# A change to a kernel

A Trainium2 kernel in raw Bass. Each change is traced through the code before it is run; then its result is given, and at the end why.

## The inputs

From the reference program:

~~~python
D_MODEL = 1024
BATCH = 1
SEQ = 512
DEPTH = 2
GRID_W = 64
CTX_LEN = 256
HEAD_DIM = 128
N_Q_HEADS = 4
N_KV_HEADS = 2
ATTN_WIDTH = N_Q_HEADS * HEAD_DIM
KV_WIDTH = N_KV_HEADS * HEAD_DIM
CONV_WIDTH = D_MODEL - ATTN_WIDTH
SHORT_CONV_K = 3
IN_PROJ_WIDTH = ATTN_WIDTH + 2 * KV_WIDTH + 3 * CONV_WIDTH
PROJ_SPLITS = (ATTN_WIDTH,
               ATTN_WIDTH + KV_WIDTH,
               ATTN_WIDTH + 2 * KV_WIDTH,
               ATTN_WIDTH + 2 * KV_WIDTH + CONV_WIDTH,
               ATTN_WIDTH + 2 * KV_WIDTH + 2 * CONV_WIDTH)
Q_BLOCK = 128
ROPE_THETA = 10000.0
POOL_WINDOWS = (2, 4, 8, 16)
N_POOL_GROUPS = len(POOL_WINDOWS)
POOL_GROUP = D_MODEL // N_POOL_GROUPS
D_FF = 2816
FFN_CONV_K = 3
N_MOD = 6
EPS = 1e-6
N_EVEN = (DEPTH + 1) // 2
N_ODD = DEPTH // 2
kernel_name = "hybrid_gqa_shortconv_pool_convglu_dit"
_drawn_inputs = setup_inputs
def setup_inputs(seed: int = 0) -> dict:
    key = jax.random.key(seed)
    ks = jax.random.split(key, 24)
    f32 = jnp.float32
    nrm = lambda k, shape, s: jax.random.normal(k, shape, f32) * s
    d = D_MODEL
    return {
        "x": nrm(ks[0], (BATCH, SEQ, d), 1.0),
        "c": nrm(ks[1], (BATCH, d), 1.0),
        "ctx": nrm(ks[2], (BATCH, CTX_LEN, d), 1.0),
        "c_ctx": nrm(ks[3], (d,), 1.0),
        "ada_w": nrm(ks[4], (DEPTH, d, N_MOD * d), 0.5 * d ** -0.5),
        "ada_b": nrm(ks[5], (DEPTH, N_MOD * d), 0.02),
        "mix_norm": 1.0 + nrm(ks[6], (DEPTH, d), 0.02),
        "ffn_norm": 1.0 + nrm(ks[7], (DEPTH, d), 0.02),
        "even_w_in": nrm(ks[8], (N_EVEN, d, IN_PROJ_WIDTH), d ** -0.5),
        "even_q_gain": 1.0 + nrm(ks[9], (N_EVEN, HEAD_DIM), 0.02),
        "even_k_gain": 1.0 + nrm(ks[10], (N_EVEN, HEAD_DIM), 0.02),
        "even_conv_w": nrm(ks[11], (N_EVEN, SHORT_CONV_K, CONV_WIDTH), SHORT_CONV_K ** -0.5),
        "even_w_out": nrm(ks[12], (N_EVEN, ATTN_WIDTH + CONV_WIDTH, d), (ATTN_WIDTH + CONV_WIDTH) ** -0.5),
        "odd_pool_w": nrm(ks[13], (N_ODD, N_POOL_GROUPS, POOL_GROUP, POOL_GROUP), POOL_GROUP ** -0.5),
        "odd_pool_scale": 1.0 + nrm(ks[14], (N_ODD, d), 0.02),
        "ffn_w_up": nrm(ks[15], (DEPTH, d, 2 * D_FF), d ** -0.5),
        "ffn_conv_w": nrm(ks[16], (DEPTH, FFN_CONV_K, D_FF), FFN_CONV_K ** -0.5),
        "ffn_conv_b": nrm(ks[17], (DEPTH, D_FF), 0.02),
        "ffn_w_down": nrm(ks[18], (DEPTH, D_FF, d), D_FF ** -0.5),
    }
def setup_inputs(seed=0):
    import zlib
    import numpy as np
    out = dict(_drawn_inputs(seed))
    spreads = {}
    factors = {'ctx': 7.528,
     'c_ctx': 2.768,
     'mix_norm': 5.342,
     'ffn_norm': 34.449,
     'even_q_gain': 64.0,
     'even_k_gain': 64.0,
     'odd_pool_scale': 64.0,
     'ffn_conv_b': 50.305}
    for name, (base, spread) in spreads.items():
        noise = np.random.default_rng([zlib.crc32(name.encode()), seed]).standard_normal(out[name].shape)
        drawn = base * np.exp(spread * noise) if base else spread * noise
        out[name] = __import__('jax').numpy.asarray(drawn.astype(out[name].dtype))
    for name, factor in factors.items():
        out[name] = (out[name] * factor).astype(out[name].dtype)
    return out
~~~

## The kernel

This version passes the check below. Parts that the changes do not touch are left out, as marked.

~~~python
import numpy as np
import concourse.bass as bass
from concourse import mybir
from contextlib import ExitStack
from typing import NamedTuple
P = 128
D, SEQ, CTX = 1024, 512, 256
KT = D // P
TT = SEQ // P
HQ, HKV, HD = 4, 2, 128
KEYS = CTX + SEQ
JT = KEYS // P
FF = 2816
FT = FF // P
PARTS = [(0, 8), (8, 8), (16, 6)]
WINDOWS = (2, 4, 8, 16)
PAD = 8
EPS = 1e-6
GRID_W = 64
THETA = 10000.0
W_IN_COLS = [0, 512, 768, 256, 1536, 2048, 1024, 1792, 2304, 1280]
OUT0 = 10
FFN_SLOTS = FT + 4 * len(PARTS)
FFN_N = [OUT0 + 4, OUT0 + 4 + FFN_SLOTS + 1]
POOL_N = OUT0 + 4 + FFN_SLOTS
N_SLOTS = FFN_N[1] + FFN_SLOTS
ADA_SLOTS = 8
ADA_RING = 3
W_BEFORE = [2, 3]
C_C, C_CC, C_ADAB, C_MIXN, C_FFNN, C_POOL, C_QG, C_KG, C_ECW = 0, 8, 16, 112, 128, 144, 152, 153, 154
C_ROWS = [128, 38, 88, 88]
SH1, SC1, G1, SH2, SC2, G2 = range(0, 48, 8)
def c_fcw(layer, tap):
    return 256 + 128 * layer + tap * FT
def c_fcb(layer):
    return 256 + 128 * layer + 3 * FT
def last_gen(n):
    if n == 0:
        return 6
    if n == 1:
        return 8
    return n + 8 if n < POOL_N else n + 11
def mixer_schedule():
    s = []
    attention = {}
    for h in range(HQ):
        t0 = 15 * h
        for q in range(4):
            attention.setdefault(t0 + 2 * q, []).append(("sc", h, q))
            attention.setdefault(t0 + 2 * q + 2, []).insert(0, ("pn", h, q))
        for j in range(JT):
            attention.setdefault(t0 + 9 + j, []).extend([("tr", h, j)] + ([("pv", h, j - 1)] if j else []))
        attention.setdefault(t0 + 15, []).extend([("pv", h, JT - 1), ("o", h)])
    head_tiles = {
        1: {2: [("st", 0)], 3: [("st", 1)], 5: [("rot", 0)], 6: [("rot", 1), ("qf", 0)], 7: [("qf", 1)]},
        2: {0: [("st", 2), ("st", 3)], 1: [("st", 4), ("qf", 2)], 3: [("rot", 3)], 4: [("rot", 4), ("qf", 3)],
            5: [("qf", 4)]},
        4: {0: [("st", 5)], 1: [("st", 6)], 5: [("rot", 5)], 6: [("rot", 6), ("qf", 5)], 7: [("qf", 6)]}}
    ada_steps = {(2, 0): 0, (3, 4): 1, (5, 0): 2, (6, 4): 3, (8, 0): 4, (9, 4): 5, (11, 4): 6, (13, 0): 7}
    conv = {5: ("cvc", 0), 6: ("cvb", 0), 8: ("cvc", 1), 9: ("cvb", 1)}
    for n in range(OUT0 + 4):
        for k in range(8):
            s.extend(attention.get(8 * (n - 3) + k, []))
            s.append(("mm", n, k))
            s.extend(head_tiles.get(n, {}).get(k, []))
            if (n, k) in ada_steps:
                s.append(("ada", ada_steps[n, k]))
            if n and k % 2 == 0:
                s.append(("sp", n + 1, k // 2))
        s.append(("ev", n))
        if n in conv:
            s.append(conv[n])
    return s
MIX = mixer_schedule()
T_USE = {u: i for i, u in enumerate(u for u in MIX if u[0] in ("ada", "tr") or u[0] in ("st", "rot") and u[1] >= 5)}
T_FFN0 = len(T_USE)
T_OUT = T_FFN0 + 12
T_READY = {u: i for i, u in enumerate(u for u in T_USE if u[0] != "ada")}
AUX_USE = {u: i + 3 for i, u in enumerate(u for u in MIX if u[0] in ("st", "rot") and u[1] < 5)}
AUX_NORM = [1] + [3 + len(AUX_USE) + 2 * i for i in range(3)]
SC_USE = {u: i for i, u in enumerate(u for u in MIX if u[0] == "sc")}
ROTS = [u for u in MIX if u[0] == "rot"]
ADA0 = 8
ADA1 = 12
BY_POOL = (6, 7)
POOL_ORDER = BY_POOL + tuple(range(6))
class Slot(NamedTuple):
    n: object
    r: int
    half: object
    g: object
    gr: int
    gh: object
START = [("tokens", 0), ("tokens", 1), ("ada", 0), ("tokens", 2), ("ada", 1), ("tokens", 3), ("ada", 2),
         ("tokens", 4), ("tokens", 5), ("ada", 3), ("ada", 4), ("ada", 5), ("ada", 6), ("ada", 7)]
def slot_at(n0, i=0, u=0):
    g0 = last_gen(n0)
    return Slot(n0 + u + 2 * i, (n0 + u) % 2, (n0 + u) // 2 + i, g0 + u + 2 * i, (g0 + u) % 2, (g0 + u) // 2 + i)
def build(nc, x, c, ctx, c_ctx, ada_w, ada_b, mix_norm, ffn_norm, w_in, q_gain, k_gain, conv_w, w_out,
          pool_w, pool_scale, w_up, fconv_w, fconv_b, w_down, ident_d, perm_d, rope_d, edge_counts_d, out):
    f32, f32r = mybir.dt.float32, mybir.dt.float32r
    ALU, ACT, AX = mybir.AluOpType, mybir.ActivationFunctionType, mybir.AxisListType
    with ExitStack() as stack:
        def sb(name, shape, dt=f32):
            return stack.enter_context(nc.sbuf_tensor(name, shape, dt))
        def sem(name):
            return stack.enter_context(nc.semaphore(name))
        xT = sb("xT", [P, KT, SEQ])
        a_hi, a_lo = sb("a_hi", [P, KT, SEQ], f32r), sb("a_lo", [P, KT, SEQ], f32r)
        h_hi, h_lo = sb("h_hi", [P, 10, SEQ], f32r), sb("h_lo", [P, 10, SEQ], f32r)
        QK = HQ * SEQ + HKV * KEYS
# ... lines 112 to 117 left out
        acc = sb("acc", [P, 2, SEQ])
# ... lines 119 to 121 left out
        ident, ones = sb("ident", [P, P]), sb("ones", [P, P])
        perm = gp[:, 0, 1:1 + P]
        col = sb("col", [P, 4 * P])
        mod = sb("mod", [P, 2, 48])
        modc = sb("modc", [P, 16])
        gain = sb("gain", [P, 5, KT])
        gainc = sb("gainc", [P, KT])
        silu_c = sb("silu_c", [P, 16])
        eps = sb("eps", [P, 1])
        cstat = sb("cstat", [P, 4])
        small = sb("small", [P, 16])
        inv4 = small[:, 12:16]
        red = small[:, 8:9]
        sm = small[:, 0:8].rearrange("p (q a) -> p q a", a=2)
        ctxa_hi = h_hi[:, 4:8, :].rearrange("p a (b t) -> p (a b) t", b=2)
        ctxa_lo = h_lo[:, 4:8, :].rearrange("p a (b t) -> p (a b) t", b=2)
        ctx_t = [cb[:, :, :].rearrange("p a (b t) -> p (a b) t", b=2),
                 tbl[:, 2:4, :].rearrange("p a (b t) -> p (a b) t", b=2)]
        stage = tmp[:, :, :].rearrange("p (a b) t -> p a (b t)", b=2)
        p_t = tmp[:, :, :].rearrange("p a t -> p (a t)").rearrange("p (q k) -> p q k", q=4)
        ss, inv_wide, sq, nt = tmp[:, 0, :], tmp[:, 1, :], tmp[:, 2:4, :], tmp[:, 4:6, :]
        ada_flat = ada_raw[:, :, :].rearrange("p a b -> p (a b)")
        WP = SEQ + 2 * PAD
# ... lines 145 to 150 left out
        pair = [stack.enter_context(nc.psum_tensor(f"pair{i}", [P, 2, SEQ], f32)) for i in range(2)]
        pS = stack.enter_context(nc.psum_tensor("pS", [P, 2, SEQ], f32))
        pT = stack.enter_context(nc.psum_tensor("pT", [P, SEQ], f32))
        pO = stack.enter_context(nc.psum_tensor("pO", [P, SEQ], f32))
# ... lines 155 to 164 left out
        ada_mm = sem("ada_mm")
        w_hi_done, w_split = sem("w_hi_done"), sem("w_split")
        w_quarter = sem("w_quarter")
        t_ready, t_read = sem("t_ready"), sem("t_read")
        aux_ready = sem("aux_ready")
        aux_read = [sem(f"aux_read{i}") for i in range(3)]
        prod_done = sem("prod_done")
        acc_done = sem("acc_done")
        ada_ready = sem("ada_ready")
        ada3_loaded, row_copied, ada_cols = sem("ada3_loaded"), sem("row_copied"), sem("ada_cols")
        silu_done, mods_done, gains_done = sem("silu_done"), sem("mods_done"), sem("gains_done")
        ctx_ss, ctx_std, ctx_scaled = sem("ctx_ss"), sem("ctx_std"), sem("ctx_scaled")
        ctxa_full, ctxa_half, ctxa_ready = sem("ctxa_full"), sem("ctxa_half"), sem("ctxa_ready")
        inv_ready = sem("inv_ready")
        sq_ready, ss_added = sem("sq_ready"), sem("ss_added")
        n_ready, a_half, a_ready = sem("n_ready"), sem("a_half"), sem("a_ready")
        pad_ready, pool_full = sem("pad_ready"), sem("pool_full")
        win_seq, win_summed = sem("win_seq"), sem("win_summed")
        qsq_ready, qn_ready, q_full, q_half, q_done = (
# ... lines 184 to 193 left out
        def aux_read_at(u):
            rows = [v + 1 for v in AUX_NORM]
            if u in rows:
                return n_ready, (rows.index(u) + 1) * KT
            return aux_read[u % 3], len([v for v in range(u % 3, u + 1, 3) if v not in rows])
        def aux_wait(eng, u):
            if u >= 3:
                eng.wait_ge(*aux_read_at(u - 3))
# ... lines 202 to 204 left out
        def bank_evacuated(g):
            return evac[g % 2], 2 * (g // 2)
        def pairs(eng, trips, body, unroll=False):
            if unroll:
                for i in range(trips):
                    body(i)
            else:
                with eng.Fori(0, trips) as i:
                    body(i)
        def bank_done(s, v):
            return evac[s.gr], 2 * s.gh + v + 1
        def apad(k):
            return apads[k % 2 + (2 if k in BY_POOL else 0)]
        def pooled(k):
            return sq[:, k % 2, :] if k in BY_POOL else gp[:, k % 2, 1:1 + SEQ]
        def window_sum(k, engine, places, link):
            src, lo_i, hi_i = apad(k), 0, WP
            for level in range(k // 2 + 1):
                left, right = (1, 0) if level == 0 else (2 ** (level - 1), 2 ** (level - 1))
                last = level == k // 2
                lo_i, hi_i = (PAD, PAD + SEQ) if last else (lo_i + left, hi_i - right)
                dst = pooled(k) if last else places[level % 2][:, lo_i:hi_i]
                ins = engine.tensor_tensor(dst, src[:, lo_i - left:hi_i - left], src[:, lo_i + right:hi_i + right],
                                           ALU.add)
                link(ins, last)
                src = places[level % 2]
        def edges(row):
            return row.rearrange("p (a t) -> p a t", t=8)[:, 0:SEQ // 8:SEQ // 8 - 1, :]
        def q_raw(i):
            return tmp[:, 2 * (i % 3), :] if i < 5 else tbl[:, 2, :] if i == 5 else cb[:, 0, :]
        def q_sq(i):
            return tmp[:, 2 * (i % 3) + 1, :] if i < 5 else tbl[:, 3, :] if i == 5 else cb[:, 1, :]
        def q_view(t, i):
            if i not in (2, 3, 4):
                h = i if i < 2 else i - 3
                return t[:, h * SEQ:(h + 1) * SEQ]
            keys = t[:, HQ * SEQ:].rearrange("p (h t) -> p h t", h=HKV)
            return keys[:, :, 0:CTX] if i == 2 else keys[:, i - 3, CTX:KEYS]
        def q_src(i):
            return q_raw(i).rearrange("p (h t) -> p h t", h=HKV) if i == 2 else q_raw(i)
        def stat_bank(unit):
            return aux[AUX_USE[unit] % 3] if unit in AUX_USE else pT[:, :]
        def stat_ready(unit):
            return (aux_ready, AUX_USE[unit] + 1) if unit in AUX_USE else (t_ready, T_READY[unit] + 1)
        def stat_read(unit):
            if unit in AUX_USE:
                return aux_read_at(AUX_USE[unit])
            return t_read, T_USE[unit] + 1
        final_tiles = tmp[:, 2:6, :]
        FINAL_N = N_SLOTS - 4
        block = stack.enter_context(nc.Block())
        @block.sync
        def _(sp):
            sp.dma_start(ident[:], ident_d).then_inc(const_loaded, 16)
            sp.wait_ge(rows_zero, 1)
            stage_rows = acc[:, 0, :].rearrange("p (a b) -> p a b", a=4)
            def rows(t, r, src):
                n = src.shape[0]
                sp.dma_start(stage_rows[r:r + n, t, :], src).then_inc(rows_loaded, 16)
                return r + n
            r = rows(0, 0, c.rearrange("a (k p) -> (a k) p", p=P))
# ... lines 266 to 277 left out
            def load(r, src):
                nk = src.shape[1]
                for k in (0, nk // 2):
                    sp.dma_start(w_raw[:, r, k * 256:(k + nk // 2) * 256].rearrange("p (k n) -> p k n", n=256),
                                 src[:, k:k + nk // 2, :]).then_inc(w_loaded[r], 16)
            for kind, i in START:
                if (kind, i) == ("ada", 4):
                    sp.wait_ge(set_up, 1)
                    sp.dma_start(perm, perm_d).then_inc(rope_loaded, 16)
                    sp.dma_start(tbl[:, 0:2, :], rope_d.rearrange("p (a t) -> p a t", a=2)).then_inc(rope_loaded, 16)
# ... lines 288 to 315 left out
                    def up(i):
                        for u in range(2):
                            s = slot_at(n0, i, u)
                            sp.wait_ge(w_split, s.n - 1)
                            for g in range(2):
                                sp.dma_start(w_raw[:, s.r, :].rearrange("p (k g n) -> p k g n", k=KT, g=2)[:, :, g, :],
                                             up_v[:, :, g, j0 + 2 * i + u, :]).then_inc(w_loaded[s.r], 16)
                    pairs(sp, nk // 2, up)
                    n0 += nk
                    def down(i):
                        for u in range(2):
                            s = slot_at(n0, i, u)
                            sp.wait_ge(w_split, s.n - 1)
                            load(s.r, down_v[:, j0:j0 + nk, 2 * i + u, :])
# ... lines 330 to 344 left out
        def _(pool):
            src0 = ada_w[0].rearrange("(k p) (b n) -> p k b n", p=P, n=512)
            src1 = ada_w[1].rearrange("(k p) (b n) -> p k b n", p=P, n=512)
            def chunk(src, col_block, q):
                pool.dma_start(ada_raw[:, q % 2, :].rearrange("p (k n) -> p k n", k=2),
                               src[:, 2 * q:2 * q + 2, col_block, :]).then_inc(ada_loaded[q % 2], 16)
            def ada_sum(b, src, col_block, next_src, next_block, first=False):
                for q in range(4):
# ... lines 353 to 363 left out
                    else:
                        for kk in range(2):
                            pool.wait_ge(acc_done, 7 * b + 2 * q - 1 + kk)
                            nc.gpsimd.tensor_tensor(acc[:, 0, :], acc[:, 0, :], w[:, kk], ALU.add)\
                                .then_inc(acc_done, 1)
                    if q < 2 or next_src is not None:
                        pool.wait_ge(acc_done, 7 * b + 2 * q + 1)
                        if q < 2:
                            chunk(src, col_block, q + 2)
                        else:
                            chunk(next_src, next_block, q - 2)
            def lo_by_pool(n):
                pool.wait_ge(w_split, n)
                pool.wait_ge(w_hi_done, n + 1)
                nc.gpsimd.tensor_tensor(w_lo[:, n % 2, :], w_raw[:, n % 2, :], w_hi[:, n % 2, :].bitcast(f32),
                                        ALU.subtract).then_inc(w_split, 1)
            pool.wait_ge(ada_mm, 8)
            chunk(src0, 4, 0)
            chunk(src0, 4, 1)
# ... lines 383 to 389 left out
            ada_sum(ADA0 + ADA1 - 1, src1, ADA1 - 1, None, None)
            pool.wait_ge(ada_ready, ADA0 + ADA1)
            steps = [0]
            def link(ins, last):
                if last:
                    ins.then_inc(win_summed, 1)
                else:
                    steps[0] += 1
                    ins.then_inc(win_seq, 1)
                    pool.wait_ge(win_seq, steps[0])
            for i, k in enumerate(BY_POOL):
                pool.wait_ge(pad_ready, i + 1)
                if i:
                    pool.wait_ge(win_summed, i)
                window_sum(k, nc.gpsimd, pool_win, link)
            lo_by_pool(POOL_N + 1)
            lo_by_pool(POOL_N + 2)
        @block.tensor
        def _(pe):
            def product(dst, lh, ll, rh, rl, start, stop):
                nc.tensor.matmul(dst, lh, rh, start=start, stop=False)
                nc.tensor.matmul(dst, lh, rl, start=False, stop=False)
                return nc.tensor.matmul(dst, ll, rh, start=False, stop=stop)
            def norm_stat(norm):
                u = AUX_NORM[norm]
                pe.wait_ge(ss_added, (norm + 1) * KT)
                aux_wait(pe, u)
                for i in range(TT):
                    ins = nc.tensor.matmul(aux[u % 3][:, i:i + 1], ss[:, i * P:(i + 1) * P], ones[:, 0:1],
                                           start=True, stop=True)
                ins.then_inc(aux_ready, 1)
            def norm_rows(norm):
                u = AUX_NORM[norm] + 1
                pe.wait_ge(inv_ready, norm + 1)
                aux_wait(pe, u)
                for i in range(TT):
                    ins = nc.tensor.transpose(aux[u % 3][:, i * P:(i + 1) * P], inv_wide[:, i * P:(i + 1) * P],
                                              ident[:])
                ins.then_inc(aux_ready, 1)
            def stat(u, rhs):
                aux_wait(pe, u)
                nc.tensor.matmul(aux[u % 3], ones[:], rhs, start=True, stop=True).then_inc(aux_ready, 1)
            def step(s, idx, k, nk, rhs_h, rhs_l, ready=None):
                if idx == 0:
                    pe.wait_ge(w_split, s.n + 1)
                    pe.wait_ge(evac[s.gr], 2 * s.gh)
                if ready is not None:
                    pe.wait_ge(*ready)
                for m in range(2):
                    at = k * 256 + m * P
                    ins = product(pair[s.gr][:, m, :], w_hi[:, s.r, at:at + P], w_lo[:, s.r, at:at + P],
                                  rhs_h, rhs_l, idx == 0, idx == nk - 1)
                if idx == nk - 1:
                    ins.then_inc(mm_done, 1)
# ... lines 444 to 449 left out
            def token_tile(i):
                pe.wait_ge(x_loaded[i % 3], 16 * (i // 3 + 1))
                if i >= TT:
                    pe.wait_ge(ctx_scaled, i - TT + 1)
                if i >= 2:
                    pe.wait_ge(*bank_evacuated(i))
                for kt in range(KT):
                    ins = nc.tensor.transpose(pair[i % 2][:, kt // 4, kt % 4 * P:(kt % 4 + 1) * P],
                                              stage[:, i % 3, kt * P:(kt + 1) * P], ident[:])
                ins.then_inc(mm_done, 1)
# ... lines 460 to 472 left out
            def ada_row_columns(b):
                pe.wait_ge(row_copied, b + 1)
                if b == 0:
                    pe.wait_ge(*aux_read_at(0))
                for i in range(4):
                    at = 2 * (4 * b + i)
                    ins = nc.tensor.transpose(aux[0][:, at:at + 2], acc[0:2, b % 2, i * P:(i + 1) * P],
                                              ident[0:2, 0:2])
                ins.then_inc(ada_cols, 1)
# ... lines 482 to 531 left out
                        ready = (cv_ready, kt - 3) if kt >= 4 else (o_read, kt + 1)
                    step(s, k, kt, KT, h_hi[:, kt, :], h_lo[:, kt, :], ready)
            def ada_reduce(b, use):
                pe.wait_ge(acc_done, 7 * b + 7)
                if isinstance(use, int) and use == 0:
                    pe.wait_ge(mods_done, 1)
                else:
                    pe.wait_ge(t_read, use)
                for i in range(4):
                    ins = nc.tensor.matmul(pT[:, i:i + 1], acc[:, 0, i * P:(i + 1) * P], ones[:, 0:1],
                                           start=True, stop=True)
                ins.then_inc(ada_ready, 1)
            for unit in MIX:
                kind = unit[0]
                if kind == "mm":
                    in_mm(unit[1], unit[2])
                elif kind == "ada":
                    ada_reduce(unit[1], T_USE[unit])
                elif kind == "st":
                    pe.wait_ge(qsq_ready, unit[1] + 1)
                    if unit in AUX_USE:
                        stat(AUX_USE[unit], q_sq(unit[1]))
                    else:
                        pe.wait_ge(t_read, T_USE[unit])
                        nc.tensor.matmul(pT[:, :], ones[:], q_sq(unit[1]), start=True, stop=True).then_inc(t_ready, 1)
                elif kind == "rot":
                    if unit == ROTS[0]:
                        pe.wait_ge(rope_loaded, 32)
                    pe.wait_ge(qn_ready, ROTS.index(unit) + 1)
                    if unit in AUX_USE:
                        aux_wait(pe, AUX_USE[unit])
                    else:
                        pe.wait_ge(t_read, T_USE[unit])
                    nc.tensor.matmul(stat_bank(unit), perm, q_raw(unit[1]), start=True, stop=True)\
                        .then_inc(stat_ready(unit)[0], 1)
# ... lines 567 to 602 left out
            def out_transposes(m):
                pe.wait_ge(*bank_done(slot_at(FINAL_N + m // 2), m % 2))
                pe.wait_ge(t_read, T_OUT + m)
                for b in range(TT):
                    ins = nc.tensor.transpose(pT[:, b * P:(b + 1) * P],
                                              final_tiles[:, m % 4, b * P:(b + 1) * P], ident[:])
                ins.then_inc(t_ready, 1)
# ... lines 610 to 613 left out
                    def up(i):
                        for u in range(2):
                            for k in range(KT):
                                step(slot_at(n0, i, u), k, k, KT, a_hi[:, k, :], a_lo[:, k, :],
                                     (a_ready, norm * KT + k + 1) if part == 0 and u == 0 else None)
                                if l == 0 and u == 1 and k == 4:
                                    ada_reduce(ADA0 + j0 // 2 + i, T_FFN0 + j0 // 2 + i)
# ... lines 621 to 624 left out
                    def down(i):
                        for u in range(2):
                            for k in range(nk):
                                step(slot_at(n0, i, u), k, k, nk, h_hi[:, k, :], h_lo[:, k, :],
                                     (h_ready, q0 + k + 1) if u == 0 else None)
                                if l == 0 and part == 2 and k == 4 and 2 * i + u == 3:
                                    ada_reduce(ADA0 + ADA1 - 1, T_OUT - 1)
                                if last and k == 3 and 2 * i + u > 0:
                                    for v in range(2):
                                        out_transposes(2 * (2 * i + u - 1) + v)
# ... lines 635 to 657 left out
        def _(act):
            def hi_of_slot(s):
                act.wait_ge(w_loaded[s.r], 32 * (W_BEFORE[s.r] + s.half + 2))
                act.wait_ge(mm_done, s.g + 1)
                nc.scalar.activation(w_hi[:, s.r, :], w_raw[:, s.r, :], ACT.Copy).then_inc(w_hi_done, 1)
            def hi_of_first(n):
                act.wait_ge(w_loaded[n], 32 * (W_BEFORE[n] + 1))
                nc.scalar.activation(w_hi[:, n, :], w_raw[:, n, :], ACT.Copy).then_inc(w_hi_done, 1)
            def hi_quarter(n, c):
                if c == 0:
                    act.wait_ge(w_loaded[n % 2], 32 * (W_BEFORE[n % 2] + n // 2 + 1))
                    act.wait_ge(mm_done, last_gen(n - 2) + 1)
                part = slice(c * 512, (c + 1) * 512)
                nc.scalar.activation(w_hi[:, n % 2, part], w_raw[:, n % 2, part], ACT.Copy)\
                    .then_inc(w_hi_done if c == 3 else w_quarter, 1)
            def square(norm, k, final):
                act.wait_ge(*final)
                f = norm * KT + k
                if f >= 2:
                    act.wait_ge(ss_added, f - 1)
                nc.scalar.activation(sq[:, k % 2, :], xT[:, k, :], ACT.Square).then_inc(sq_ready, 1)
            def norm_std(norm):
                u = AUX_NORM[norm]
                act.wait_ge(aux_ready, u + 1)
                nc.scalar.activation(inv4, aux[u % 3][:, 0:TT], ACT.Sqrt, bias=eps[:, 0:1], scale=1.0 / D)\
                    .then_inc(aux_read[u % 3], 1)
            def norm_tiles(norm, shift, ks):
                for k in ks:
                    act.wait_ge(n_ready, norm * KT + k + 1)
                    nc.scalar.activation(a_hi[:, k, :], nt[:, k % 2, :], ACT.Identity,
                                         bias=shift[:, k:k + 1]).then_inc(a_half, 1)
# ... lines 689 to 692 left out
            def tokens_out(i, dst):
                act.wait_ge(mm_done, i + 1)
                nc.scalar.activation(dst, pair[i % 2][:, 0, :].rearrange("p (k t) -> p k t", k=4), ACT.Copy)\
                    .then_inc(evac[i % 2], 1)
            def copy_rows(b):
                act.wait_ge(ada_mm, 2 * b + 2)
                if b >= 2:
                    act.wait_ge(ada_cols, b - 1)
                nc.scalar.activation(acc[0:2, b % 2, :], ada_row_bank[b % 2][0:2, :], ACT.Copy)\
                    .then_inc(row_copied, 1)
# ... lines 703 to 728 left out
            for k in range(KT):
                act.wait_ge(ctxa_full, k + 1)
                nc.scalar.activation(ctxa_hi[:, k, :], ctx_t[k // 4][:, k % 4, :], ACT.Copy).then_inc(ctxa_half, 1)
            def q_evac(i, g, b, n):
                act.wait_ge(mm_done, g + 1)
                if i >= 5:
                    act.wait_ge(ctxa_ready, KT)
                elif i >= 3:
                    act.wait_ge(q_done, i - 2)
                nc.scalar.activation(q_sq(i), pair[g % 2][:, b, :], ACT.Square).then_inc(qsq_ready, 1)
                nc.scalar.activation(q_raw(i), pair[g % 2][:, b, :], ACT.Copy).then_inc(evac[g % 2], n)
            def evac_in(n):
                s = slot_at(n)
                if n in (0, 3):
                    i = 0 if n == 0 else 5
                    q_evac(i, s.g, 0, 1)
                    q_evac(i + 1, s.g, 1, 1)
                elif n == 2:
                    for g, b, j in ((9, 0, 2), (9, 1, 4), (10, 0, 0)):
                        act.wait_ge(mm_done, g + 1)
                        nc.scalar.activation(v_hi[:, j:j + 2, :],
                                             pair[g % 2][:, b, :].rearrange("p (a n) -> p a n", a=2), ACT.Copy)\
                            .then_inc(v_half, 1)
                elif n == 1:
                    q_evac(2, 8, 0, 2)
                    q_evac(3, 7, 0, 1)
                    q_evac(4, 7, 1, 1)
                elif n in (4, 7):
                    act.wait_ge(mm_done, s.g + 1)
                    if n == 4:
                        act.wait_ge(q_done, 7)
                    for v in range(2):
                        nc.scalar.activation(tbl[:, 2 + v, :], pair[s.gr][:, v, :], ACT.Copy).then_inc(evac[s.gr], 1)
                elif n >= OUT0:
                    for v in range(2):
                        square(1, 2 * (n - OUT0) + v, bank_done(s, v))
            for unit in MIX:
# ... lines 766 to 774 left out
                elif kind == "qf":
                    i = unit[1]
                    act.wait_ge(q_full, i + 1)
                    nc.scalar.activation(q_view(qk_hi, i), q_src(i), ACT.Copy).then_inc(q_half, 1)
                elif kind == "sc":
# ... lines 780 to 786 left out
                elif kind == "tr":
                    _, h, j = unit
                    act.wait_ge(t_ready, T_READY[unit] + 1)
                    if h * JT + j >= 2:
                        act.wait_ge(pv_done, h * JT + j - 1)
                    nc.scalar.activation(h_hi[:, 8 + j % 2, :], pT[:, :], ACT.Copy).then_inc(pt_half, 1)
                elif kind == "o":
                    h = unit[1]
# ... lines 795 to 811 left out
            def pad_row(i):
                k = POOL_ORDER[i]
                act.wait_ge(n_ready, 2 * KT + i + 1)
                if k in range(2, BY_POOL[0]):
                    act.wait_ge(pool_full, k - 1)
                nc.scalar.activation(apad(k)[:, PAD:PAD + SEQ], nt[:, i % 2, :], ACT.Identity,
                                     bias=mod[:, 1, SH1 + k:SH1 + k + 1]).then_inc(pad_ready, 1)
# ... lines 819 to 846 left out
                    def out_copy(m):
                        act.wait_ge(t_ready, len(T_READY) + m + 1)
                        if m >= 2:
                            act.wait_ge(out_sent[m % 2], 16 * (m // 2))
                        nc.scalar.activation(tmp[:, m % 2, :], pT[:, :], ACT.Copy).then_inc(t_read, 1)
                    def down(i):
                        for u in range(2):
                            s = slot_at(n0, i, u)
                            if final and l == 0:
                                for v in range(2):
                                    square(2, 2 * (2 * i + u) + v, bank_done(s, v))
                            if not final or s.n + 2 < min(N_SLOTS, n0 + 5):
                                hi_of_slot(s)
                            if final and l == 1:
                                for v in range(2):
                                    out_copy(2 * (2 * i + u) + v)
# ... lines 863 to 879 left out
        def _(dve):
            steps = [0]
            def chain(ins):
                steps[0] += 1
                ins.then_inc(dve_seq, 1)
                dve.wait_ge(dve_seq, steps[0])
            def lo(dst, full, hi):
                return nc.vector.tensor_tensor(dst, full, hi.bitcast(f32), ALU.subtract)
            def lo_of_slot(n, r):
                dve.wait_ge(w_hi_done, n + 1)
                lo(w_lo[:, r, :], w_raw[:, r, :], w_hi[:, r, :]).then_inc(w_split, 1)
            def lo_quarter(n, c):
                part = slice(c * 512, (c + 1) * 512)
                if c == 3:
                    dve.wait_ge(w_hi_done, n + 1)
                else:
                    dve.wait_ge(w_quarter, 3 * (n - 2) + c + 1)
                ins = lo(w_lo[:, n % 2, part], w_raw[:, n % 2, part], w_hi[:, n % 2, part])
                if c == 3:
                    ins.then_inc(w_split, 1)
            def lo_next(s):
                lo_of_slot(s.n + 2, s.r)
            def residual(dst, s, v, factor, old):
                if v == 0:
                    dve.wait_ge(mm_done, s.g + 1)
                nc.vector.scalar_tensor_tensor(out=dst, in0=pair[s.gr][:, v, :], scalar=factor, in1=old,
                                               op0=ALU.mult, op1=ALU.add).then_inc(evac[s.gr], 1)
            def add_square(norm, k):
                f = norm * KT + k
                dve.wait_ge(sq_ready, f + 1)
                if k == 0:
                    nc.vector.tensor_copy(ss, sq[:, 0, :]).then_inc(ss_added, 1)
                else:
                    dve.wait_ge(ss_added, f)
                    nc.vector.tensor_tensor(ss, ss, sq[:, k % 2, :], ALU.add).then_inc(ss_added, 1)
            def rms_inverse(norm):
                dve.wait_ge(*aux_read_at(AUX_NORM[norm]))
                chain(nc.vector.reciprocal(inv4, inv4))
                nc.vector.tensor_copy(inv_wide.rearrange("p (i t) -> p i t", i=TT),
                                      inv4.unsqueeze(2).to_broadcast([P, TT, P])).then_inc(inv_ready, 1)
            def norm_scaled(norm, i, k):
                u = AUX_NORM[norm] + 1
                if i == 0:
                    dve.wait_ge(aux_ready, u + 1)
                nc.vector.scalar_tensor_tensor(out=nt[:, i % 2, :], in0=xT[:, k, :], scalar=gain[:, norm, k:k + 1],
                                               in1=aux[u % 3], op0=ALU.mult, op1=ALU.mult).then_inc(n_ready, 1)
            def scaled(norm, k):
                if k >= 2:
                    dve.wait_ge(a_ready, norm * KT + k - 1)
                norm_scaled(norm, k, k)
            def normed_lo(norm, k, shift):
                dve.wait_ge(a_half, norm * KT + k + 1)
                nc.vector.scalar_tensor_tensor(out=a_lo[:, k, :], in0=nt[:, k % 2, :], scalar=shift[:, k:k + 1],
                                               in1=a_hi[:, k, :].bitcast(f32), op0=ALU.add, op1=ALU.subtract)\
                    .then_inc(a_ready, 1)
            def norm_tiles(norm, shift, between=None):
                if norm:
                    rms_inverse(norm)
                for k in range(KT + 1):
                    if k < KT:
                        scaled(norm, k)
                    if k:
                        normed_lo(norm, k - 1, shift)
                    if k == 4 and between is not None:
                        between()
            def gain_of(dst, scale_at, layer, gain_col):
                chain(nc.vector.scalar_tensor_tensor(out=dst, in0=mod[:, layer, scale_at:scale_at + 8], scalar=1.0,
                                                     in1=col[:, gain_col:gain_col + 8], op0=ALU.add, op1=ALU.mult))
            def ada_columns(b, dst, bias):
                dve.wait_ge(ada_ready, b + 1)
                nc.vector.tensor_tensor(dst, pT[:, 0:4], bias, ALU.add).then_inc(t_read, 1)
            nc.vector.memset(acc[:, 0, :], 0.0).then_inc(rows_zero, 1)
            nc.vector.memset(ones[:, :], 1.0)
            nc.vector.memset(gp[:, :, :], 0.0)
            nc.vector.memset(eps[:, :], EPS).then_inc(set_up, 1)
            def tokens_out(i, dst):
                dve.wait_ge(mm_done, i + 1)
                dve.wait_ge(*half_evacuated(i))
                nc.vector.tensor_copy(dst, pair[i % 2][:, 1, :].rearrange("p (k t) -> p k t", k=4))\
                    .then_inc(evac[i % 2], 1)
            def half_evacuated(g):
                return evac[g % 2], 2 * (g // 2) + 1
# ... lines 962 to 1017 left out
            for unit in MIX:
# ... lines 1019 to 1026 left out
                        dve.wait_ge(w_split, 2)
                    lo_quarter(unit[1], unit[2])
                elif kind == "st":
                    i = unit[1]
                    dve.wait_ge(*stat_read(unit))
                    chain(nc.vector.reciprocal(q_sq(i), q_sq(i)))
                    g = C_KG if i in (2, 3, 4) else C_QG
                    nc.vector.scalar_tensor_tensor(out=q_raw(i), in0=q_raw(i), scalar=col[:, g:g + 1], in1=q_sq(i),
                                                   op0=ALU.mult, op1=ALU.mult)\
                        .then_inc(q_full if i == 2 else qn_ready, 1)
                elif kind == "rot":
                    i = unit[1]
                    dve.wait_ge(*stat_ready(unit))
                    nc.vector.tensor_tensor(q_sq(i), stat_bank(unit), tbl[:, 1, :], ALU.mult)\
                        .then_inc(stat_read(unit)[0], 1)
                    chain(nc.vector.tensor_tensor(q_raw(i), q_raw(i), tbl[:, 0, :], ALU.mult))
                    nc.vector.tensor_tensor(q_raw(i), q_raw(i), q_sq(i), ALU.add).then_inc(q_full, 1)
                elif kind == "qf":
                    i = unit[1]
# ... lines 1046 to 1053 left out
                elif kind == "pn":
                    _, h, q = unit
                    dve.wait_ge(s_read, SC_USE[("sc", h, q)] + 1)
                    chain(nc.vector.reciprocal(sm[:, q, 1:2], sm[:, q, 1:2]))
                    nc.vector.tensor_scalar(p_t[:, q, :], p_t[:, q, :], sm[:, q, 1:2], None, ALU.mult)\
                        .then_inc(p_ready, 1)
                elif kind == "tr":
                    _, h, j = unit
                    dve.wait_ge(pt_half, h * JT + j + 1)
                    lo(h_lo[:, 8 + j % 2, :], pT[:, :], h_hi[:, 8 + j % 2, :]).then_inc(t_read, 1)
                elif kind == "o":
                    h = unit[1]
# ... lines 1066 to 1081 left out
            def window_mean(k):
                if k in BY_POOL:
                    dve.wait_ge(win_summed, k - BY_POOL[0] + 1)
                else:
                    dve.wait_ge(pad_ready, POOL_ORDER.index(k) + 1)
                    if k >= 2:
                        dve.wait_ge(a_ready, 2 * KT + k - 1)
                    window_sum(k, nc.vector, dve_win, lambda ins, last: chain(ins))
                row, ident_row = pooled(k), apad(k)[:, PAD:PAD + SEQ]
                if k:
                    dve.wait_ge(pool_full, k)
                chain(nc.vector.tensor_tensor(edge, edges(row), edge_counts[:, k // 2], ALU.mult))
                chain(nc.vector.scalar_tensor_tensor(out=row, in0=row, scalar=1.0 / WINDOWS[k // 2], in1=ident_row,
                                                     op0=ALU.mult, op1=ALU.subtract))
                nc.vector.tensor_tensor(edges(row), edge, edges(ident_row), ALU.subtract).then_inc(pool_full, 1)
            def pool_scaled(i):
                k = POOL_ORDER[i]
                if i >= 2:
                    dve.wait_ge(pad_ready, i - 1)
                norm_scaled(2, i, k)
            def pooled_lo(k):
                dve.wait_ge(a_half, 2 * KT + k + 1)
                lo(a_lo[:, k, :], pooled(k), a_hi[:, k, :]).then_inc(a_ready, 1)
            for l in range(2):
                n0 = FFN_N[l]
                norm = 1 + 2 * l
                if l == 0:
                    gain_of(gain[:, 1, :], SC2, 0, C_FFNN)
                norm_tiles(norm, mod[:, l, SH2:SH2 + 8], (lambda: lo_next(slot_at(n0 - 1))) if l == 0 else None)
                if l == 1:
                    dve.wait_ge(w_split, n0 + 2)
                for part, (j0, nk) in enumerate(PARTS):
                    q0 = l * FT + j0
                    def up(i):
                        for u in range(2):
# ... lines 1117 to 1123 left out
                            nc.vector.scalar_tensor_tensor(
                                out=cb[:, v, :], in0=gp[:, v, 0:SEQ], scalar=col[:, bass.ds(c_fcw(l, 0) + jj, 1)],
                                in1=cb[:, v, :], op0=ALU.mult, op1=ALU.add).then_inc(tap_done, 1)
                            dve.wait_ge(tap_done, q + 1)
                            nc.vector.scalar_tensor_tensor(
                                out=cb[:, v, :], in0=gp[:, v, 2:2 + SEQ], scalar=col[:, bass.ds(c_fcw(l, 2) + jj, 1)],
                                in1=cb[:, v, :], op0=ALU.mult, op1=ALU.add).then_inc(conv_ready, 1)
                            dve.wait_ge(g_ready, q + 1)
                            nc.vector.tensor_tensor(cb[:, v, :], cb[:, v, :], pair[s.gr][:, 1, :], ALU.mult)\
# ... lines 1133 to 1139 left out
                    def down(i):
                        for u in range(2):
# ... lines 1142 to 1146 left out
                            for v in range(2):
                                m = 2 * (2 * i + u) + v
                                old = xT[:, m, :]
                                if final and l == 1:
                                    if m >= 4:
                                        dve.wait_ge(t_ready, len(T_READY) + m - 3)
                                    dst = final_tiles[:, m % 4, :]
                                else:
# ... lines 1155 to 1163 left out
                if l == 0:
# ... lines 1165 to 1170 left out
                                                  ALU.mult))
                    dve.wait_ge(count_loaded, 16)
                    rms_inverse(2)
                    for i in range(4):
                        pool_scaled(i)
                    for k in range(KT):
                        window_mean(k)
                        if k + 4 < KT:
                            pool_scaled(k + 4)
                        if k:
                            pooled_lo(k - 1)
                    pooled_lo(KT - 1)
                    for t in range(4):
                        s = Slot(POOL_N, POOL_N % 2, POOL_N // 2, POOL_N + 8 + t, t % 2, (POOL_N + 8 + t) // 2)
                        for v in range(2):
                            m = 2 * t + v
                            residual(xT[:, m, :], s, v, gain[:, 4, m:m + 1], xT[:, m, :])
                        for v in range(2):
                            add_square(3, 2 * t + v)
_INS = ["x", "c", "ctx", "c_ctx", "ada_w", "ada_b", "mix_norm", "ffn_norm", "even_w_in", "even_q_gain",
        "even_k_gain", "even_conv_w", "even_w_out", "odd_pool_w", "odd_pool_scale", "ffn_w_up", "ffn_conv_w",
        "ffn_conv_b", "ffn_w_down"]
def shape_constants():
    f = np.float32
    ident = np.eye(P, dtype=f)
# ... lines 1196 to 1206 left out
    return {"ident": ident, "perm": perm, "rope": rope, "edge_counts": np.ascontiguousarray(np.tile(inv, (P, 1)))}
def kernel(**inputs):
# ... lines 1209 to 1215 left out
    for name, a in given.items():
        a = np.ascontiguousarray(a)
        arrays[f"in_{name}_dram"] = a
        args.append(nc.dram_tensor(f"in_{name}_dram", a.shape, _mybir.dt.from_np(a.dtype), kind="ExternalInput").ap())
    args.append(nc.dram_tensor("out_0_dram", (1, SEQ, D), _mybir.dt.float32, kind="ExternalOutput").ap())
# ... lines 1221 to 1224 left out
~~~

## The check

Each version is built for the chip and then run in the instruction-level simulator with its race detector on. The run must end, and the outputs must be finite and agree with the reference within bounds. A version can fail by a data race, a semaphore race, a deadlock, NaN or inf, wrong values, a read of memory that it has not written, or a refusal by the build. The simulator fills memory that was never written with NaN and refuses most reads of bytes that still belong to an earlier tile.

## Change 1, to the kernel above

~~~diff
--- before.py
+++ after.py
@@ -44,29 +44,33 @@
     s = []
     attention = {}
     for h in range(HQ):
-        t0 = 15 * h
+        t0 = 15 * h + 2
         for q in range(4):
             attention.setdefault(t0 + 2 * q, []).append(("sc", h, q))
-            attention.setdefault(t0 + 2 * q + 2, []).insert(0, ("pn", h, q))
+            if q:
+                attention[t0 + 2 * q].append(("pn", h, q - 1))
+        attention.setdefault(t0 + 7, []).append(("pn", h, 3))
         for j in range(JT):
             attention.setdefault(t0 + 9 + j, []).extend([("tr", h, j)] + ([("pv", h, j - 1)] if j else []))
         attention.setdefault(t0 + 15, []).extend([("pv", h, JT - 1), ("o", h)])
     head_tiles = {
         1: {2: [("st", 0)], 3: [("st", 1)], 5: [("rot", 0)], 6: [("rot", 1), ("qf", 0)], 7: [("qf", 1)]},
-        2: {0: [("st", 2), ("st", 3)], 1: [("st", 4), ("qf", 2)], 3: [("rot", 3)], 4: [("rot", 4), ("qf", 3)],
-            5: [("qf", 4)]},
-        4: {0: [("st", 5)], 1: [("st", 6)], 5: [("rot", 5)], 6: [("rot", 6), ("qf", 5)], 7: [("qf", 6)]}}
+        2: {0: [("st", 2)], 1: [("st", 3)], 2: [("rot", 2)], 3: [("rot", 3), ("qf", 2), ("st", 4)],
+            4: [("qf", 3)], 5: [("qf", 4)]},
+        4: {1: [("st", 5)], 3: [("st", 6)], 5: [("rot", 5)], 6: [("qf", 5)], 7: [("rot", 6), ("qf", 6)]}}
     ada_steps = {(2, 0): 0, (3, 4): 1, (5, 0): 2, (6, 4): 3, (8, 0): 4, (9, 4): 5, (11, 4): 6, (13, 0): 7}
     conv = {5: ("cvc", 0), 6: ("cvb", 0), 8: ("cvc", 1), 9: ("cvb", 1)}
     for n in range(OUT0 + 4):
+        free = [k for k in range(8) if not any(u[0] == "sc" for u in attention.get(8 * (n - 3) + k, []))]
+        split_steps = free[::2] if len(free) == 8 else free[:4]
         for k in range(8):
             s.extend(attention.get(8 * (n - 3) + k, []))
             s.append(("mm", n, k))
             s.extend(head_tiles.get(n, {}).get(k, []))
             if (n, k) in ada_steps:
                 s.append(("ada", ada_steps[n, k]))
-            if n and k % 2 == 0:
-                s.append(("sp", n + 1, k // 2))
+            if n and k in split_steps:
+                s.append(("sp", n + 1, split_steps.index(k)))
         s.append(("ev", n))
         if n in conv:
             s.append(conv[n])
@@ -83,6 +87,7 @@
 ADA0 = 8
 ADA1 = 12
 BY_POOL = (6, 7)
+LO_BY_POOL = (2, 3, 4, 5)
 POOL_ORDER = BY_POOL + tuple(range(6))
 class Slot(NamedTuple):
     n: object
@@ -130,6 +135,7 @@
         eps = sb("eps", [P, 1])
         cstat = sb("cstat", [P, 4])
         small = sb("small", [P, 16])
+        ada4 = modc[:, 0:4]
         inv4 = small[:, 12:16]
         red = small[:, 8:9]
         sm = small[:, 0:8].rearrange("p (q a) -> p q a", a=2)
@@ -171,6 +177,7 @@
         prod_done = sem("prod_done")
         acc_done = sem("acc_done")
         ada_ready = sem("ada_ready")
+        ada_summed = sem("ada_summed")
         ada3_loaded, row_copied, ada_cols = sem("ada3_loaded"), sem("row_copied"), sem("ada_cols")
         silu_done, mods_done, gains_done = sem("silu_done"), sem("mods_done"), sem("gains_done")
         ctx_ss, ctx_std, ctx_scaled = sem("ctx_ss"), sem("ctx_std"), sem("ctx_scaled")
@@ -239,9 +246,9 @@
                 h = i if i < 2 else i - 3
                 return t[:, h * SEQ:(h + 1) * SEQ]
             keys = t[:, HQ * SEQ:].rearrange("p (h t) -> p h t", h=HKV)
-            return keys[:, :, 0:CTX] if i == 2 else keys[:, i - 3, CTX:KEYS]
+            return keys[:, :, 0:CTX] if i == 4 else keys[:, i - 2, CTX:KEYS]
         def q_src(i):
-            return q_raw(i).rearrange("p (h t) -> p h t", h=HKV) if i == 2 else q_raw(i)
+            return q_raw(i).rearrange("p (h t) -> p h t", h=HKV) if i == 4 else q_raw(i)
         def stat_bank(unit):
             return aux[AUX_USE[unit] % 3] if unit in AUX_USE else pT[:, :]
         def stat_ready(unit):
@@ -402,6 +409,11 @@
                 if i:
                     pool.wait_ge(win_summed, i)
                 window_sum(k, nc.gpsimd, pool_win, link)
+            pool.wait_ge(a_ready, 2 * KT + LO_BY_POOL[0])
+            for k in LO_BY_POOL:
+                pool.wait_ge(a_half, 2 * KT + k + 1)
+                nc.gpsimd.tensor_tensor(a_lo[:, k, :], pooled(k), a_hi[:, k, :].bitcast(f32), ALU.subtract)\
+                    .then_inc(a_ready, 1)
             lo_by_pool(POOL_N + 1)
             lo_by_pool(POOL_N + 2)
         @block.tensor
@@ -538,8 +550,7 @@
                 else:
                     pe.wait_ge(t_read, use)
                 for i in range(4):
-                    ins = nc.tensor.matmul(pT[:, i:i + 1], acc[:, 0, i * P:(i + 1) * P], ones[:, 0:1],
-                                           start=True, stop=True)
+                    ins = nc.tensor.transpose(pT[:, i * P:(i + 1) * P], acc[:, 0, i * P:(i + 1) * P], ident[:])
                 ins.then_inc(ada_ready, 1)
             for unit in MIX:
                 kind = unit[0]
@@ -750,9 +761,9 @@
                                              pair[g % 2][:, b, :].rearrange("p (a n) -> p a n", a=2), ACT.Copy)\
                             .then_inc(v_half, 1)
                 elif n == 1:
-                    q_evac(2, 8, 0, 2)
-                    q_evac(3, 7, 0, 1)
-                    q_evac(4, 7, 1, 1)
+                    q_evac(2, 7, 0, 1)
+                    q_evac(3, 7, 1, 1)
+                    q_evac(4, 8, 0, 2)
                 elif n in (4, 7):
                     act.wait_ge(mm_done, s.g + 1)
                     if n == 4:
@@ -947,7 +958,10 @@
                                                      in1=col[:, gain_col:gain_col + 8], op0=ALU.add, op1=ALU.mult))
             def ada_columns(b, dst, bias):
                 dve.wait_ge(ada_ready, b + 1)
-                nc.vector.tensor_tensor(dst, pT[:, 0:4], bias, ALU.add).then_inc(t_read, 1)
+                nc.vector.reduce_sum(ada4, pT[:, :].rearrange("p (a b) -> p a b", b=P), axis=AX.X)\
+                    .then_inc(ada_summed, 1)
+                dve.wait_ge(ada_summed, b + 1)
+                nc.vector.tensor_tensor(dst, ada4, bias, ALU.add).then_inc(t_read, 1)
             nc.vector.memset(acc[:, 0, :], 0.0).then_inc(rows_zero, 1)
             nc.vector.memset(ones[:, :], 1.0)
             nc.vector.memset(gp[:, :, :], 0.0)
@@ -1033,7 +1047,7 @@
                     g = C_KG if i in (2, 3, 4) else C_QG
                     nc.vector.scalar_tensor_tensor(out=q_raw(i), in0=q_raw(i), scalar=col[:, g:g + 1], in1=q_sq(i),
                                                    op0=ALU.mult, op1=ALU.mult)\
-                        .then_inc(q_full if i == 2 else qn_ready, 1)
+                        .then_inc(q_full if i == 4 else qn_ready, 1)
                 elif kind == "rot":
                     i = unit[1]
                     dve.wait_ge(*stat_ready(unit))
@@ -1100,6 +1114,8 @@
                     dve.wait_ge(pad_ready, i - 1)
                 norm_scaled(2, i, k)
             def pooled_lo(k):
+                if k - 1 in LO_BY_POOL:
+                    dve.wait_ge(a_ready, 2 * KT + k)
                 dve.wait_ge(a_half, 2 * KT + k + 1)
                 lo(a_lo[:, k, :], pooled(k), a_hi[:, k, :]).then_inc(a_ready, 1)
             for l in range(2):
@@ -1177,7 +1193,7 @@
                         window_mean(k)
                         if k + 4 < KT:
                             pool_scaled(k + 4)
-                        if k:
+                        if k and k - 1 not in LO_BY_POOL:
                             pooled_lo(k - 1)
                     pooled_lo(KT - 1)
                     for t in range(4):
~~~

### Trace

1. Hunks in order.
   - `mixer_schedule`: `t0` moves by 2, `pn` units move, `head_tiles` are reordered, and `sp` units go to steps without `sc`.
   - `LO_BY_POOL` is added.
   - `ada4` is a view of `modc[:, 0:4]`, and semaphore `ada_summed` is new.
   - `q_view`/`q_src`: context keys become tile 4, sequence keys tiles 2 and 3.
   - Pool takes four low halves into `a_lo[:, 2..5, :]`, with increments on `a_ready`.
   - `ada_reduce` becomes four 128x128 transposes filling `pT`.
   - `q_evac` order at n=1 becomes tiles 2, 3 from g=7, then 4 from g=8.
   - `ada_columns` does `reduce_sum`, then an add.
   - The `st` unit signals `q_full` for tile 4.
   - `pooled_lo` gains a wait and skips 2..5.

2. Are there still four `sp` quarters per slot? The `sc` steps fall at T=2,4,6,8; 17,19,21,23; 32,34,36,38; 47,49,51,53.
   - n=1,2,6,10..13: nothing in the way, steps 0,2,4,6.
   - n=3: free 0,1,3,5,7, using 0,1,3,5. n=4: 1,2,3,4. n=5: 0,2,4,6.
   - n=7: 1,3,5,7. n=8: 0,1,2,3. n=9: 0,2,4,6 out of five.
   
   Each has exactly c=0..3 in order. `3 * (n - 2) + c + 1` on `w_quarter` counts only that order, so it still matches. At n=7 the last quarter follows `mm(7,7)` and precedes `mm(8,0)`, where PE waits for `w_split`.

3. Attention order. `pn(h, q-1)` now follows `sc(h, q)` on DVE. Could DVE block on something behind it? `pn(q-1)` waits for `s_read` of the earlier `sc`; that unit stands earlier in MIX on every engine. `p_t[:, q, :]` and `sm[:, q, 1:2]` are indexed by q, so a later block does not overwrite them. `pn(h,3)` at t0+7 precedes `tr(h,0)` at t0+9. At t0+15 the old head's `pv`, `o` are appended before the next head's `sc`. The bodies of `sc` are left out.

4. Does the later end of attention reach the output projection too late? Head 3 has t0=47, so `o` stands at T=62, before `mm(10,6)`. The printed `ready` asks `(o_read, kt + 1)` for kt<4. In the old code `o` of head 3 stood at T=60, before `mm(10,4)`, so kt=3 is used at k≥4 there. The mapping from k to kt is partly left out; conv tiles first would place kt=3 at k=7, after T=62. The printed lines do not show a cycle.

5. Head tile counters. MIX order is st0, st1, rot0, rot1, st2, st3, rot2, rot3, st4, then st5, st6, rot5, rot6.
   - `qn_ready` comes from st0, 1, 2, 3, 5, 6, giving 1..6. `ROTS` is rot0, 1, 2, 3, 5, 6, so rot2 waits for 3 and rot6 for 6. These match.
   - `q_full` comes from rot0, rot1, rot2, rot3, st4, rot5, rot6. `qf` i waits for i+1: tile 2 needs 3 (rot2), tile 4 needs 5 (st4). These match.
   - `qsq_ready` follows `q_evac` order 0..6, as PE's `unit[1] + 1` needs.
   - `AUX_USE` is still nine uses, 3..11; `AUX_NORM` is unchanged. st4 has use 11, bank 2, and waits for use 8, st3. rot2 has use 9, bank 0, and waits for use 6, rot1. Every reader stands earlier in MIX, so these waits can be met.

6. Tile buffers. `q_evac(2, 7, 0, 1)` writes `tmp[:, 4:6]`, which was `nt`. Its wait `mm_done >= 8` comes after the sequence products of slot 1, hence after norm 0 finished. Tile 3 reuses tile 0's rows behind `q_done >= 1`, tile 4 reuses tile 1's behind `q_done >= 2`. `qf` 0 and 1 both stand in n=1 before `ev` 1, so ACT is not stuck. The evac counts stay two for g=7 (1+1) and two for g=8. `keys[:, i - 2, CTX:KEYS]` gives heads 0, 1 for i=2, 3; tile 4 fills `[:, :, 0:CTX]` for both. The gain test `i in (2, 3, 4)` still covers all keys, and only the four sequence tiles plus 5, 6 are rotated. Whether PE's wait before the first `sc` covers all five tiles is in left-out lines.

7. `pT` uses at n=4: st5 (k=1), tr0, st6 (k=3), tr1 (k=4), tr2, rot5 (k=5), tr3 (k=6), tr4, rot6 (k=7). `T_USE` and `T_READY` are derived from MIX, and PE waits for `t_read >= T_USE` before each write, so one use is live at a time. ACT at `ev` 4 waits for `q_done >= 7`; `qf` 6 stands at (4,7), just before, so it is satisfied before `tbl[:, 2 + v, :]` is overwritten.

8. `ada_reduce` now fills the whole of `pT`. The waits `mods_done` or `t_read >= use` precede it, and the last transpose carries `ada_ready`; the TensorE page says matmuls complete in program order, so all four have landed. Values: `pT[p, i*128+b] = acc[b, i*128+p]`; summing over b gives what the ones product gave. Operands are fp32 128x128 into one 2 KiB bank, with `ident` loaded first. `reduce_sum` makes [P,4] into `ada4`.

9. Same-engine read after write on DVE: the add reads `ada4` right after the reduction. The Trainium skill's VectorE page warns that the drain does not protect this; `.then_inc(ada_summed, 1)` with `dve.wait_ge(ada_summed, b + 1)` does. The count runs with `ada_ready`'s b, so it also works inside loops. The next reduction waits for `ada_ready`, which PE gives only after the add's `t_read`. Is `modc` still needed? It is named for the context modulation; the first ada unit is at (2,0), after the context product g=8 of slot 1 in PE order, and its `ada_ready` comes after that. Its reads are left out, but no later printed read of `modc` exists.

10. `a_ready` in pooling starts at 16. DVE gives lo0 (17) and lo1 (18). Pool waits for `2 * KT + 2` = 18, then gives 19..22 for k=2..5. `pooled_lo(6)` has k-1=5 in the tuple, so DVE waits for 22 before giving 23, then 24 for k=7. Increments from two engines are therefore ordered; no wait can be met by the wrong one.

11. Does Pool read `pooled(k)` before it is final, or does DVE overwrite it early? ACT's `a_half` for k is what Pool waits on; ACT's source depends on `pool_full` (those ACT lines are left out). `gp[:, 0]` of k=2 is rewritten at k=4 behind `a_ready >= 19`, that is Pool's lo2; `gp[:, 1]` of k=3 at k=5 behind 20. k=4 and k=5 are followed by 6, 7 in `sq`. Later `gp` writers follow DVE's wait for 22. Old PE reads of `a_lo` precede the layer-0 down products, which the norm 2 statistics depend on.

12. Could that be a cycle? DVE at k=4 needs ACT's half for k=2, which needs `pool_full` 3, given at k=2; `pool_scaled(7)` is issued at k=3. Pool's window sums for 6 and 7 need only the first two pads. `lo_by_pool` comes afterwards, and its `w_split` is needed only in layer 1. This closes. Operands are SBUF only, legal for GpSimd, and the fp32r output has the form of `lo_by_pool`.

13. Weighing: no fault is found in printed lines. The riskiest new access is Pool's read of `pooled(k)` beside DVE's rewriting of `gp`, closed by `dve.wait_ge(a_ready, 2 * KT + k - 1)`. The remaining doubt is the unseen `sc` and `in_mm` waits. The forecast is that the version passes.

Verdict before the run: it passes the check (chance of passing: 82 in 100).

### Result

The version passed the check.

## Why change 1 passed

A near version deadlocked:

~~~text
DeadlockException: Deadlock detected!
simulate(): machine quiescent with 18 timeline(s) still parked — deadlock:
  core 0 I-131: parked on SemWait { wait: SyncWait { sync_type: semaphore, id: 118, ant_name: Some("w_split"), wait_mode: sem_ge_imm, wait_value: Some(9), wait_reg: None }, receive_overhead_ns: 0 }
  core 0 I-1943: parked on SemWait { wait: SyncWait { sync_type: semaphore, id: 118, ant_name: Some("w_split"), wait_mode: sem_ge_imm, wait_value: Some(9), wait_reg: None }, receive_overhead_ns: 12 }
[cut]
~~~

From that version to this one:

~~~diff
--- before.py
+++ after.py
@@ -62,6 +62,6 @@
     conv = {5: ("cvc", 0), 6: ("cvb", 0), 8: ("cvc", 1), 9: ("cvb", 1)}
     for n in range(OUT0 + 4):
-        free = [k for k in range(7) if not any(u[0] == "sc" for u in attention.get(8 * (n - 3) + k, []))]
-        split_steps = free[::2] if len(free[::2]) >= 4 else free[-4:]
+        free = [k for k in range(8) if not any(u[0] == "sc" for u in attention.get(8 * (n - 3) + k, []))]
+        split_steps = free[::2] if len(free) == 8 else free[:4]
         for k in range(8):
             s.extend(attention.get(8 * (n - 3) + k, []))
@@ -70,5 +70,5 @@
             if (n, k) in ada_steps:
                 s.append(("ada", ada_steps[n, k]))
-            if n and k in split_steps[:4]:
+            if n and k in split_steps:
                 s.append(("sp", n + 1, split_steps.index(k)))
         s.append(("ev", n))
~~~

The easiest place to break was the placing of the split quarters. Each slot from 2 to 14 gets its low half from four `sp` units, and only c=3 increments `w_hi_done` and `w_split`: `then_inc(w_hi_done if c == 3 else w_quarter, 1)` on ACT and `if c == 3: ins.then_inc(w_split, 1)` on DVE. The rule, from the code: every n from 1 needs exactly four split steps.

With `t0 = 15 * h + 2`, head 2's `sc` units fall at T=32, 34, 36, 38, which is n=7, k=0, 2, 4, 6. The near version took `free` from `range(7)`, so n=7 had only 1, 3, 5; `free[-4:]` returned three, and quarter 3 of slot 8 was never emitted. `w_split` therefore stays at 8. Its message shows waits on `w_split` for 9: likely PE's `pe.wait_ge(w_split, s.n + 1)` for slot 8 and SP's `sp.wait_ge(w_split, n - 1)` for slot 10. DVE's quarter 3 of slot 9 cannot supply it, since it waits for `w_hi_done` 10, also one short.

This version's `for k in range(8)` adds k=7, giving 1, 3, 5, 7. All other n also give four.

The trace in hindsight. The forecast was right. Step 2 decided it: it counted the quarters for every n and found 1, 3, 5, 7 at n=7, the step group for slot 8, where the near version had three. The recount agrees for n=3, 4, 5, 8 and 9 too. Step 13 names Pool's read of `pooled(k)` as the riskiest access; the near run shows that the thinner margin was in step 2. Steps 3, 4, 6, 9 and 11 leaned on left-out lines (`sc`, `in_mm`, the reads of `modc`, ACT's half for pooling). The pass settles those doubts for the simulator only; no chip run is shown.

To carry over. When a schedule change places a fixed number of sub-steps in the gaps left by other units, count the gaps for every iteration, above all the fullest, and check that the sub-step carrying the semaphore increment is emitted.
